# A change to a kernel

A Trainium2 kernel in Tile. Each change is traced through the code before it is run; then its result is given, and at the end why.

## The inputs

From the reference program:

~~~python
D_MODEL = 1024
BATCH = 1
SEQ = 1024
DEPTH = 1
GRID_W = 64
D_MIX = D_MODEL
D_CONV = D_MIX // 2
D_ATTN = D_MIX - D_CONV
HEAD_DIM = 64
N_HEADS = D_ATTN // HEAD_DIM
CONV_WIDTH = 31
NA_ROWS = 8
NA_COLS = 16
D_FF = -(-8 * D_MODEL // (3 * 256)) * 256
D_IN = 2 * D_CONV + 3 * D_ATTN
EPS = 1e-6
kernel_name = "hybrid_conformer_conv_neighbourhood_attn_block"
_drawn_inputs = setup_inputs
def setup_inputs(seed: int = 0) -> dict:
    key = jax.random.key(seed)
    ks = jax.random.split(key, 16)
    f32 = jnp.float32
    n = lambda k, shape, s: (jax.random.normal(k, shape, f32) * s).astype(f32)
    return {
        "x": n(ks[0], (BATCH, SEQ, D_MODEL), 1.0),
        "norm1_g": 1.0 + n(ks[1], (DEPTH, D_MODEL), 0.02),
        "w_in": n(ks[2], (DEPTH, D_MODEL, D_IN), D_MODEL ** -0.5),
        "q_norm_g": 1.0 + n(ks[3], (DEPTH, HEAD_DIM), 0.02),
        "k_norm_g": 1.0 + n(ks[4], (DEPTH, HEAD_DIM), 0.02),
        "rpb": n(ks[5], (DEPTH, N_HEADS, 2 * NA_ROWS - 1, 2 * NA_COLS - 1), 0.1),
        "dw_kernel": n(ks[6], (DEPTH, CONV_WIDTH, D_CONV), CONV_WIDTH ** -0.5),
        "dw_bias": n(ks[7], (DEPTH, D_CONV), 0.02),
        "conv_ln_g": 1.0 + n(ks[8], (DEPTH, D_CONV), 0.02),
        "conv_ln_b": n(ks[9], (DEPTH, D_CONV), 0.02),
        "w_out": n(ks[10], (DEPTH, D_MIX, D_MODEL), D_MIX ** -0.5),
        "norm2_g": 1.0 + n(ks[11], (DEPTH, D_MODEL), 0.02),
        "w_gate": n(ks[12], (DEPTH, D_MODEL, D_FF), D_MODEL ** -0.5),
        "w_up": n(ks[13], (DEPTH, D_MODEL, D_FF), D_MODEL ** -0.5),
        "w_down": n(ks[14], (DEPTH, D_FF, D_MODEL), D_FF ** -0.5),
    }
def setup_inputs(seed=0):
    import zlib
    import numpy as np
    out = dict(_drawn_inputs(seed))
    spreads = {}
    factors = {'norm1_g': 5.151,
     'q_norm_g': 8.0,
     'k_norm_g': 8.0,
     'rpb': 5.783,
     'dw_bias': 11.391,
     'conv_ln_g': 19.796,
     'conv_ln_b': 19.197,
     'norm2_g': 4.093}
    for name, (base, spread) in spreads.items():
        noise = np.random.default_rng([zlib.crc32(name.encode()), seed]).standard_normal(out[name].shape)
        drawn = base * np.exp(spread * noise) if base else spread * noise
        out[name] = __import__('jax').numpy.asarray(drawn.astype(out[name].dtype))
    for name, factor in factors.items():
        out[name] = (out[name] * factor).astype(out[name].dtype)
    return out
~~~

## The kernel

This version passes the check below. Parts that the changes do not touch are left out, as marked.

~~~python
import numpy as np
import concourse.bass as bass
import concourse.tile as tile
from concourse import bacc, bass_utils, mybir
F32 = mybir.dt.float32
F32R = mybir.dt.float32r
AF = mybir.ActivationFunctionType
OP = mybir.AluOpType
PSUM = bass.MemoryType.PSUM
P = 128
D = 1024
S = 1024
KB = D // P
DC = 512
NH = 8
HD = 64
CW = 31
FF = 2816
FB = FF // P
EPS = 1e-6
NEG = -1e30
GW = 64
AR = 12
SIDE = ((16, 17, 18, 19, 20, 21, 22),) * 2 + ((16, 17, 18, 19, 20, 21, 22, 23, 24),) + (tuple(range(16, 28)),)
WIN = ((0, 24, 8), (8, 32, 0), (24, 32, 0), (40, 24, 0))
def layout(v):
    f = {k: np.asarray(a)[0] for k, a in v.items()}
    w_in = f["w_in"]
    ag = w_in[:, :2 * DC].reshape(KB, P, 8, P).transpose(2, 1, 0, 3)
    qkv = w_in[:, 2 * DC:].reshape(4, 2, P, 3, 512).transpose(3, 0, 2, 1, 4)
    gu = np.stack([f["w_gate"], f["w_up"]]).reshape(2, KB, P, FB, P).transpose(3, 0, 2, 1, 4)
    order = [m + h * FB // 2 for m in range(FB // 2) for h in range(2)]
    gs = gu[order[:4]].reshape(4, 2, P, 2, 512)
    wq = f["w_out"].reshape(2, 2, 2, P, 2, 512)[::-1].transpose(0, 4, 1, 3, 2, 5)
    w4 = np.stack([np.concatenate([wq[k, d].ravel(), gs[:, d, :, k].ravel()]) for k in range(2) for d in range(2)])
    wd = f["w_down"].reshape(FB, P, D)
    par = np.concatenate([
        f["norm1_g"].reshape(KB, P).T,
        f["dw_kernel"].reshape(CW, 4, P).transpose(2, 1, 0).reshape(P, 4 * CW),
        f["dw_bias"].reshape(4, P).T,
        f["conv_ln_g"].reshape(4, P).T,
        f["conv_ln_b"].reshape(4, P).T,
        np.concatenate([f["q_norm_g"]] * 2)[:, None],
        np.concatenate([f["k_norm_g"]] * 2)[:, None],
    ], axis=1)
    out = {
        "x": f["x"],
        "xt": f["x"].T.reshape(4, 2, P, 2, 512).transpose(3, 0, 2, 1, 4),
        "ag": ag.reshape(8, P, KB * P),
        "qkv": qkv.reshape(3, 4, P, 1024),
        "w4": w4.reshape(4, 256, 2048),
        "gu": gu.reshape(FB, 2, P, KB * P),
        "wd": wd,
        "g2": f["norm2_g"][None],
        "rpb": f["rpb"],
        "par": par,
    }
    return {k: np.ascontiguousarray(a) for k, a in out.items()}
def body(tc, a):
    from contextlib import ExitStack
    with ExitStack() as ctx:
        build(ctx, tc, a)
def build(ctx, tc, a):
    nc = tc.nc
    pe, act, dve, pool = nc.tensor, nc.scalar, nc.vector, nc.gpsimd
    sb = ctx.enter_context(tc.tile_pool(name="sb", bufs=1))
    ps = ctx.enter_context(tc.tile_pool(name="ps", bufs=1, space=PSUM))
    ctx.enter_context(tc.manual_schedule())
    dr = ctx.enter_context(tc.tile_pool(name="dr", bufs=1, space=bass.MemoryType.DRAM))
    def T(tag, shape, bufs, name, dt=F32):
        return sb.tile(shape, dt, tag=tag, bufs=bufs, name=name)
    def G(name, dt=F32):
        return T("G", [P, 1024], 22, name, dt)
    def R(name):
        return T("R", [P, 1024], 3, name)
    def H(name, dt=F32):
        return T("H", [P, 4096], 6, name, dt)
    def ST(name, dt=F32):
        return T("st", [P, 512], 5, name, dt)
    def SM(name, n=8):
        return T("sm", [P, 8], 16, name)[:, :n]
    def lr(w):
        return w[:, :512], w[:, 512:]
    def mm(name):
        return ps.tile([P, 512], F32, tag="mm", bufs=4, name=name)
    def tp(name):
        return ps.tile([P, 512], F32, tag="tp", bufs=2, name=name)
    def cv(name):
        return ps.tile([P, 1024], F32, tag="cv", bufs=1, name=name)
    def split(hi, lo, src, sub=(pool,)):
        act.copy(hi, src)
        n = src.shape[-1] // len(sub)
        for i, eng in enumerate(sub):
            sl = slice(i * n, (i + 1) * n)
            eng.tensor_tensor(*[w[..., sl] for w in (lo, src, hi.bitcast(F32))], OP.subtract)
    def mac(acc, l, r, start, stop):
        (lh, ll), (rh, rl) = l, r
        pe.matmul(acc, lh, rh, start=start, stop=False, skip_group_check=True)
        pe.matmul(acc, lh, rl, start=False, stop=False, skip_group_check=True)
        pe.matmul(acc, ll, rh, start=False, stop=stop, skip_group_check=True)
    woven = []
    def weave():
        if woven:
            woven.pop(0)()
    def unravel():
        while woven:
            weave()
    chunks, raws = [], {}
    pos = [0, 0]
    def want(src, name, dst, sub=(pool,)):
        chunks.append((src, name, dst, sub))
    def issue():
        if pos[0] < len(chunks):
            src, name, _, _ = chunks[pos[0]]
            raws[pos[0]] = R(name + "r")
            d = raws[pos[0]]
            if len(src.shape) == 3:
                d = d.rearrange("p (k m) -> p k m", k=src.shape[1])
            nc.sync.dma_start(d, src)
            pos[0] += 1
    def take(n=1, ahead=True):
        for _ in range(n):
            i = pos[1]
            while pos[0] <= i:
                issue()
            _, _, dst, sub = chunks[i]
            hi, lo = dst()
            split(hi, lo, raws.pop(i), sub)
            pos[1] += 1
            if ahead and pos[0] < i + 4:
                issue()
    def take_parts(jobs, n=4, sub=pool):
        i = pos[1]
        hi, lo = chunks[i][2]()
        w = 1024 // n
        def part(o):
            sl = slice(o, o + w)
            split(hi[:, sl], lo[:, sl], raws[i][:, sl], (sub,))
            if o + w == 1024:
                raws.pop(i)
                issue()
        pos[1] += 1
        jobs.extend(lambda o=o: part(o) for o in range(0, 1024, w))
    def g_pair(name, into):
        def dst():
            hl = (G(name + "h", F32R), G(name + "l", F32R))
            into.append(hl)
            return hl
        return dst
    wn = {n: [] for n in range(3)}
    wag = {(i, c): [] for i in range(2) for c in range(4)}
    for k2 in range(4):
        want(a["qkv"][1, k2], f"wk{k2}", g_pair(f"wk{k2}", wn[1]), (dve, pool))
    for c in range(4):
        for i in (1, 0):
            want(a["ag"][4 * i + c], f"ag{i}{c}", g_pair(f"ag{i}{c}", wag[i, c]))
    for n in (0, 2):
        for k2 in range(4):
            want(a["qkv"][n, k2], f"w{n}{k2}", g_pair(f"w{n}{k2}", wn[n]))
    BLK = {"B11": 0, "B12": 1, "B21": 2, "B22": 3}
    pw = {n: dr.tile([256, 2048], F32, name=n) for n in ("P1", "P2", "P3", "P4")}
    wq = {}
    def block(n):
        return a["w4"][BLK[n]] if n in BLK else pw[n]
    def sum_steps():
        def copy(n, m):
            return lambda: nc.sync.dma_start(pw[n], block(m))
        def add(n, m):
            return lambda: pool.dma_start(pw[n], block(m), accum_op=OP.add, max_dma_last_dim=2048)
        return [[copy("P1", "B12"), copy("P3", "B12")], [], [add("P1", "B11"), add("P3", "B22")], [],
                [copy("P2", "P1")], [], [add("P2", "B22")], [], [copy("P4", "P2")], [], [add("P4", "B21")]]
    def wq_dst(n, j):
        def dst():
            if j == 0:
                wq[n] = H(f"w{n}", F32R)
            return [wq[n][:, o + j * 1024:o + j * 1024 + 1024] for o in (0, 2048)]
        return dst
    for n in ("B11", "P3", "P4", "P2", "P1", "B21", "B22"):
        for j in range(2):
            want(block(n)[64 * j:64 * j + 64].rearrange("r (h e) -> (r h) e", h=2), f"{n}{j}", wq_dst(n, j))
    hT = [[H(f"hT{h}{w}", F32R).rearrange("p (k s) -> p k s", s=512) for w in range(2)] for h in range(2)]
    x_t, xr = {}, {}
    FIRST, SECOND, ALL = slice(0, 256), slice(256, 512), slice(0, 512)
    def load_x(t):
        x_t[t] = G(f"x{t}")
        nc.sync.dma_start(x_t[t], a["x"][t * P:(t + 1) * P, :])
    def load_xt(h, kp, sl):
        if (h, kp) not in xr:
            xr[h, kp] = G(f"xt{h}{kp}").rearrange("p (k s) -> p k s", s=512)
        nc.sync.dma_start(xr[h, kp][:, :, sl], a["xt"][h, kp][:, :, sl])
    for kp in range(4):
        load_xt(0, kp, FIRST)
# ... lines 193 to 196 left out
    par = T("par", [P, 146], 1, "par")
# ... lines 198 to 202 left out
    eps = T("eps", [P, 1], 1, "eps")
    dve.memset(eps, EPS)
    warm = SM("warm", 1)
# ... lines 206 to 211 left out
    t1 = [dr.tile([NH, 16, 15, ncol], F32, name=f"t1{ty}") for ty, ncol in enumerate((24, 32, 24))]
    tf = {(rh, ty): dr.tile([8, 16, NH, AR * t1[ty].shape[-1]], F32, name=f"tf{rh}{ty}")
          for rh in range(2) for ty in range(3)}
    def rstd_of(ss, scale, name):
        n = ss.shape[-1]
        sd = SM(name + "d", n)
        act.activation(sd, ss, AF.Sqrt, bias=eps, scale=scale)
        r = SM(name + "r", n)
        dve.reciprocal(r, sd)
        return r
    r1 = T("r1", [P, 8], 1, "r1")
    def h_split(h, k, sl):
        src = xr[h, k // 2][:, k % 2, sl]
        hi, lo = [w[:, k, sl] for w in hT[h]]
        act.activation(hi, src, AF.Copy, scale=g1[:, k:k + 1])
        dve.scalar_tensor_tensor(lo, src, g1[:, k:k + 1], hi.bitcast(F32), OP.mult, OP.subtract)
    def bn_sum(t, ss=None):
        st, mv = T("bn", [P, 2, 6], 2, f"sb{t}"), SM(f"sv{t}", 2)
        ss = SM(f"s1{t}", 1) if ss is None else ss
        for i in range(2):
            dve.bn_stats(st[:, i], x_t[t][:, i * 512:(i + 1) * 512])
        dve.bn_aggr(mv, st)
        dve.scalar_tensor_tensor(ss, mv[:, 0:1], mv[:, 0:1], mv[:, 1:2], OP.mult, OP.add)
        return ss, 1.0
    def sq_sum(t):
        ss = SM(f"s1{t}", 1)
        act.activation(cv(f"j{t}"), x_t[t], AF.Square, accum_out=ss)
        return ss, 1.0 / D
    def stats1(t):
        ss, scale = (bn_sum if t % 2 else sq_sum)(t)
        sd = SM(f"sd1{t}", 1)
        act.activation(sd, ss, AF.Sqrt, bias=eps, scale=scale)
        dve.reciprocal(r1[:, t:t + 1], sd)
    rb = []
    def r_rows(h):
        if not rb:
            rb.append(G("rb"))
        pt = tp(f"rb{h}")
        for i in range(4):
            pe.transpose(pt[:, i * P:(i + 1) * P], r1[:, 4 * h + i:4 * h + i + 1].to_broadcast([P, P]), ident)
        dve.tensor_copy(rb[0][:, h * 512:(h + 1) * 512], pt)
    def nat(n, t):
        z = mm(f"z{n}{t}")
        h, o = divmod(t * P, 512)
        for k in range(KB):
            mac(z, [q[:, k, o:o + P] for q in hT[h]],
                [q[:, (k % 2) * 512:(k % 2) * 512 + 512] for q in wn[n][k // 2]], k == 0, k == KB - 1)
            weave()
        return z
    u = []
    def span(t):
        lo, hi = max(0, 15 - t), min(S, S + 15 - t)
        return slice(lo, hi), slice(lo + t - 15, hi + t - 15)
# ... lines 265 to 302 left out
    def side():
        next(sides, None)
    conv = conv_taps()
    def pump(n):
        for _ in range(n):
            if not next(conv, False):
                return
    qT, kT = H("qT").rearrange("p (c s) -> p c s", s=S), H("kT").rearrange("p (c s) -> p c s", s=S)
    def head_sq(n, t, z):
# ... lines 312 to 322 left out
        sd = SM(f"d{n}{t}")
        act.activation(sd, ss, AF.Sqrt, bias=eps, scale=1.0 / HD)
        return sd
    def head_scale(n, t, z, sd):
        r = SM(f"r{n}{t}")
        dve.reciprocal(r, sd)
        dve.tensor_scalar(r, r, r1[:, t:t + 1], None, op0=OP.mult)
        zn = ST(f"zn{n}{t}")
        dve.tensor_tensor(zn.rearrange("p (h d) -> p h d", d=HD), z.rearrange("p (h d) -> p h d", d=HD),
                          r[:, :, None].to_broadcast([P, NH, HD]), OP.mult)
        return zn
    def head_T(n, t, zn):
        pt = tp(f"zt{n}{t}")
        for c in range(4):
            pe.transpose(pt[:, c * P:(c + 1) * P], zn[:, c * P:(c + 1) * P], ident)
        if n == 0:
            q5 = qT.rearrange("p c (h b i j) -> p c h b i j", h=2, b=4, j=16)
            p5 = pt.rearrange("p (c i b j) -> p c i b j", c=4, i=2, j=16)
            for i in range(2):
                act.activation(q5[:, :, t // 4, :, 2 * (t % 4) + i, :], p5[:, :, i], AF.Copy, scale=qgs)
        else:
            act.activation(kT[:, :, t * P:(t + 1) * P], pt.rearrange("p (c s) -> p c s", s=P), AF.Copy, scale=kg)
    vd = dr.tile([S, 512], F32, name="vd")
    def value_out(t, z):
        vs = ST(f"vs{t}")
        act.activation(vs, z, AF.Copy, scale=r1[:, t:t + 1])
        nc.scalar.dma_start(vd[t * P:(t + 1) * P, :], vs)
    pend = []
    def step(post=None, n_taps=4):
        todo = pend[:]
        pend.clear()
        if post is not None:
            pend.append(post)
        behind()
        for f in todo:
            f(n_taps)
        if not todo:
            pump(n_taps)
        side()
    def head_post(n, t, z):
        def f(n_taps):
            sd = head_sq(n, t, z)
            pump(1 if n == 0 else 2)
            zn = head_scale(n, t, z, sd)
            pump(1)
            woven.extend([lambda: None] * 7)
            woven.append(lambda: head_T(n, t, zn))
            if n == 0:
                side()
        return f
    def glu_step(c, h, part, accs, extra=None):
        acc = accs[part] = mm(f"gl{c}{h}{part}")
        w = [q.rearrange("p (k m) -> p k m", m=P) for q in wag[1 - part, c][0]]
        for k in range(KB):
            mac(acc, [q[:, k, :] for q in w], [q[:, k, :] for q in hT[h]], k == 0, k == KB - 1)
            weave()
        if extra:
            extra(0)
        def gate(n_taps):
            sg = accs["sg"] = ST(f"sg{c}{h}")
            row = rb[0][:, h * 512:(h + 1) * 512]
            dve.tensor_tensor(sg, acc, row, OP.mult)
            act.activation(sg, sg, AF.Sigmoid)
            dve.tensor_tensor(sg, sg, row, OP.mult)
            pump(n_taps - 1)
        def val(n_taps):
            if h == 0:
                u.append([G(f"u{c}"), False])
            dve.tensor_tensor(u[c][0][:, h * 512:(h + 1) * 512], acc, accs["sg"], OP.mult)
            u[c][1] = h == 1
            pump(3)
        step((gate, val)[part])
# ... lines 395 to 398 left out
        def fill1(ty):
            n = 15 * t1[ty].shape[-1]
            nc.sync.dma_start(t1[ty].rearrange("h j u b -> (h j) (u b)"), neg[:, :n])
        def fill2(rh, ty):
            n = 3 * AR * t1[ty].shape[-1] if ty != 1 else 2 * AR * 32
            for o in range(0, NH * AR * t1[ty].shape[-1], n):
                w = min(n, NH * AR * t1[ty].shape[-1] - o)
                nc.sync.dma_start(tf[rh, ty].rearrange("i j h c -> (i j) (h c)")[:, o:o + w], neg[:, :w])
        def run(ty, j):
            b0, shift = ((max(j - 8, 0), 15), (j, 7), (min(j, 8), 7))[ty]
            o = b0 - j + shift
            nc.sync.dma_start(t1[ty][:, j, :, b0:b0 + 16], a["rpb"][:, :, o:o + 16])
        def rows_of(rh, ty, i):
            ncol = t1[ty].shape[-1]
            a0 = max(i - 4, 0) if rh == 0 else min(i, 4)
            u0 = a0 - i + (7 if rh == 0 else 3)
            nc.sync.dma_start(tf[rh, ty][i, :, :, a0 * ncol:(a0 + 8) * ncol],
                              t1[ty][:, :, u0:u0 + 8, :].rearrange("h j u b -> j h (u b)"))
# ... lines 417 to 425 left out
    def behind(n=6):
        for _ in range(n):
            if aside_dma:
                aside_dma.pop(0)()
    def project(n, t, post):
        z = nat(n, t)
        step(post(n, t, z))
    zs = [mm(f"z1{t}") for t in range(2)]
    for kp in range(4):
        parts = []
# ... lines 436 to 456 left out
    pend.extend(head_post(1, t, zs[t]) for t in range(2))
# ... lines 458 to 477 left out
    act.activation(ss, ss, AF.Sqrt, bias=eps)
# ... lines 479 to 483 left out
    for t in range(4, 8):
        project(1, t, head_post)
        if t in (4, 6):
            take()
        if t == 4:
            bias_tables()
    for c in range(1, 4):
        for h in range(2):
            accs = {}
            for part in range(2):
                glu_step(c, h, part, accs)
                if c < 3 and part == 0 or c == 3 and (h, part) != (1, 1):
                    take(2 if c == 3 and h == part == 0 else 1)
    steps = sum_steps()
    def aside_sum():
        for f in steps.pop(0) if steps else ():
            f()
    for t in range(8):
        project(0, t, head_post)
        aside_sum()
        if t % 2 == 0:
            take()
    def table(rh, ty):
        n = AR * t1[ty].shape[-1]
        src = tf[rh, ty].rearrange("i j h c -> (i j) (h c)")
        if rh == 0 and ty == 0:
            parts = [(G(f"tab{k}")[:, :n * min(3, NH - 3 * k)], 3 * k) for k in range(3)]
        else:
            parts = [(H(f"tab{rh}{ty}")[:, :NH * n], 0)]
        heads = []
        for w, h0 in parts:
            nc.sync.dma_start(w, src[:, h0 * n:h0 * n + w.shape[-1]])
            heads += [w[:, o:o + n] for o in range(0, w.shape[-1], n)]
        return heads
    vwt, vw = {}, {}
    def load_vw(cb, g):
        c0, ncol, _ = WIN[cb]
        if g % 2 == 0:
            vwt[cb, g // 2] = G(f"vw{cb}{g}").rearrange("p (g d) -> p g d", d=512)
        vw[cb, g] = vwt[cb, g // 2][:4 * ncol, g % 2, :]
        nc.sync.dma_start(vw[cb, g], vd.rearrange("(r c) d -> r c d", c=GW)[g * 4:g * 4 + 4, c0:c0 + ncol, :])
# ... lines 525 to 527 left out
    def score_mm(i):
        s_, hp = divmod(i, 4)
        rh, cb = order[s_]
        t = rh * 4 + cb
        c0, ncol, _ = WIN[cb]
        out = []
        for hh in range(2):
            s = mm(f"s{i}{hh}")[:, :AR * ncol]
            pe.matmul(s, qT[hh * HD:(hh + 1) * HD, hp, t * P:(t + 1) * P],
                      k4[hh * HD:(hh + 1) * HD, hp, rh * 4:rh * 4 + AR, c0:c0 + ncol], start=True, stop=True)
            out.append(s)
        return out
    def score_exp(i, ss):
        s_, hp = divmod(i, 4)
        rh, cb = order[s_]
        n = AR * WIN[cb][1]
        e = es[i] = G(f"e{i}").rearrange("p (h n) -> p h n", h=2)[:, :, :n]
        rs = SM(f"rs{i}", 2)
        for hh in range(2):
            mx = SM(f"mx{i}{hh}", 1)
            dve.tensor_tensor_reduce(out=e[:, hh], in0=ss[hh], in1=tab[rh, cb][2 * hp + hh], scale=-1.0,
                                     scalar=3.0e38, op0=OP.add, op1=OP.min, accum_out=mx)
            act.activation(e[:, hh], e[:, hh], AF.Exp, bias=mx, scale=-1.0, accum_out=rs[:, hh:hh + 1])
        sums[i] = rs
    def score_norm(i):
        rs = sums.pop(i)
        dve.reciprocal(rs, rs)
        for hh in range(2):
            pool.tensor_scalar(es[i][:, hh], es[i][:, hh], rs[:, hh:hh + 1], 1.0, op0=OP.mult, op1=OP.mult)
    def flip(i):
        s_, hp = divmod(i, 4)
        m = 4 * WIN[order[s_][1]][1]
        pp[i] = cv(f"p{i}")
        for hh in range(2):
            pt = pp[i][:, hh * 512:hh * 512 + 384]
            for g in range(3):
                pe.transpose(pt[:m, g * P:(g + 1) * P], es[i][:, hh, g * m:(g + 1) * m], ident)
        pTs[i] = G(f"pT{i}").rearrange("p (n h q) -> p n h q", h=2, q=P)[:m, :3]
    def flip_out(i, hh):
        m = pTs[i].shape[0]
        (dve.tensor_copy, act.copy)[hh](pTs[i][:, :, hh], pp[i][:m, hh * 512:hh * 512 + 384].rearrange(
            "p (n q) -> p n q", q=P))
    def weigh(i):
        s_, hp = divmod(i, 4)
        rh, cb = order[s_]
        if hp == 0:
            os_[s_] = tp(f"o{s_}").rearrange("p (c q) -> p c q", c=4)
        for g in range(3):
            for hh in range(2):
                c = (2 * hp + hh) * HD
                pe.matmul(os_[s_][hh * HD:(hh + 1) * HD, hp], vw[cb, rh + g][:, c:c + HD], pTs[i][:, g, hh],
                          start=g == 0, stop=g == 2)
    rowf, diff, a11 = [], [], {}
    def evac_hi(s_):
        rh, cb = order[s_]
        if rh == 0:
            if not rowf:
                rowf.extend(G(f"rf{j}").rearrange("p (c b q) -> p c b q", c=2, b=4) for j in range(2))
            for j in range(2):
                act.copy(rowf[j][:, :, cb], os_[s_][:, 2 * j:2 * j + 2])
        else:
            a11[cb] = [w.rearrange("p (c q) -> p c q", c=4) for w in lr(G(f"a11{cb}", F32R))]
            act.copy(a11[cb][0], os_[s_])
    def evac_lo(s_, js=(0, 1)):
        rh, cb = order[s_]
        if rh == 0:
            return
        if not diff:
            diff.extend(G(f"df{j}").rearrange("p (c b q) -> p c b q", c=2, b=4) for j in range(2))
        for j in js:
            cs = slice(2 * j, 2 * j + 2)
            hi, lo = [w[:, cs] for w in a11[cb]]
            dve.tensor_tensor(lo, os_[s_][:, cs], hi.bitcast(F32), OP.subtract)
            dve.tensor_tensor(diff[j][:, :, cb], os_[s_][:, cs], rowf[j][:, :, cb], OP.subtract)
    def value(t):
        aside_sum()
        z = nat(2, t)
        step(lambda n_taps: (value_out(t, z), pump(n_taps)))
    jobs = []
    def load_window(cb):
        for g in range(4):
            load_vw(cb, g)
    for t in range(6):
        value(t)
        if t == 2:
            while aside_dma:
                behind()
            tab[0, 0] = table(0, 0)
# ... lines 616 to 620 left out
    s0 = score_mm(0)
# ... lines 622 to 625 left out
    s1 = score_mm(1)
# ... lines 627 to 633 left out
    xd = dr.tile([S, D], F32, name="xd")
    x2, xn, qop = {}, {}, {}
    def lhs(p, c, cb):
        if p == "n1":
            return [w[:, c] for w in a11[cb]]
        q, o = qop[LHS[p]], c * 512 + cb * P
        return [q[:, o:o + P], q[:, 2048 + o:2048 + o + P]]
    LHS = {"n7": "Q3", "n4": "A22", "n6": "Q2", "n5": "Q1", "n2": "A12", "n3": "Q4"}
    RHS = {"n1": "B11", "n7": "P3", "n4": "P4", "n6": "P2", "n5": "P1", "n2": "B21", "n3": "B22"}
    CB = (0, 3, 1, 2)
    def proj(p, cb, acc, cs=range(4), start=True):
        w = wq[RHS[p]]
        for c in cs:
            mac(acc, lhs(p, c, cb), [w[:, o + c * 512:o + c * 512 + 512] for o in (0, 2048)],
                start and c == 0, c == 3)
            weave()
    def q_split(n, f, j, eng):
        if j == 0:
            qop[n] = H(n, F32R)
        split(*[qop[n][:, o + j * 1024:o + j * 1024 + 1024] for o in (0, 2048)],
              f[j].rearrange("p c b q -> p (c b q)"), (eng,))
    wide = []
    def four(name):
        n = len(wide)
        wide.append(lr(cv(name)) if n % 4 == 0 else wide[n - 1] if n % 4 == 1 else None)
        return wide[n][n % 4] if n % 4 < 2 else tp(name)
    def conv_T(t):
        y = four(f"y{t}")
        for c in range(4):
            pe.transpose(y[:, c * P:(c + 1) * P], u[c][0][:, t * P:(t + 1) * P], ident)
        return y
    cs = {}
    def conv_stats(t, y):
        st6, mv, sd = SM(f"bs{t}", 6), SM(f"bm{t}", 2), SM(f"bd{t}", 1)
        dve.bn_stats(st6, y)
        dve.bn_aggr(mv, st6)
        act.activation(sd, mv[:, 1:2], AF.Sqrt, bias=eps)
        cs[t] = y, mv, sd
        if 1 <= t <= 4:
            conv_scale(t - 1)
        if t >= 4:
            conv_scale(t)
    def conv_scale(t):
        y, mv, sd = cs.pop(t)
        r = SM(f"br{t}", 1)
        dve.reciprocal(r, sd)
        if t % 2 == 0:
            xx = G(f"xh{t}")
            xh.extend([xx[:, :512], xx[:, 512:]])
        if t >= 6:
            dve.tensor_scalar(xh[t], y, mv[:, 0:1], r, op0=OP.subtract, op1=OP.mult)
        else:
            nb = SM(f"bb{t}", 1)
            dve.scalar_tensor_tensor(nb, mv[:, 0:1], -1.0, r, OP.mult, OP.mult)
            act.activation(xh[t], y, AF.Identity, bias=nb, scale=r)
    def conv_silu(h, c):
        y = four(f"z{h}{c}")
        for i in range(4):
            pe.transpose(y[:, i * P:(i + 1) * P], xh[4 * h + i][:, c * P:(c + 1) * P], ident)
        act.activation(y, y, AF.Silu, bias=lnb[:, c:c + 1], scale=lng[:, c:c + 1])
        n = ("A22", "A12")[h]
        if c == 0:
            qop[n] = H(n, F32R)
        tiles = lambda w: w.rearrange("p (b i j) -> p i b j", b=4, j=16)
        hi, lo = [tiles(qop[n][:, o + c * 512:o + c * 512 + 512]) for o in (0, 2048)]
        y4 = y.rearrange("p (i b j) -> p i b j", b=4, j=16)
        split(hi, lo, y4, (dve,))
        d, r = [tiles(w[c // 2][:, c % 2].rearrange("p b q -> p (b q)")) for w in (diff, rowf)]
        dve.tensor_tensor(d, y4, d, OP.subtract if h else OP.add)
        if h == 0:
            dve.tensor_tensor(r, r, y4, OP.subtract)
    def rows(ap, t):
        rh, cb = divmod(t, 4)
        return ap.rearrange("(h i w) d -> h i w d", h=2, w=GW)[rh, :, cb * 16:cb * 16 + 16, :]
    def load_x2(t):
        x2[t] = G(f"x2{t}")
        nc.sync.dma_start(x2[t], rows(a["x"], t))
    def put(t, d, acc, op=OP.add, eng=dve):
        w = x2[t][:, d * 512:(d + 1) * 512]
        eng.tensor_tensor(w, w, acc, op)
    xh, pb = [], {}
    def fill(*cs):
        if 0 not in pb:
            act.activation(warm, eps, AF.Sqrt)
            pb[0] = mm("n10")
        proj("n1", 0, pb[0], cs)
    def read(p, cb):
        acc = pb[cb]
        if p == "n1":
            put(4 + cb, 0, acc)
            put(4 + cb, 1, acc, OP.subtract)
        elif p == "n7":
            put(cb, 1, acc, OP.subtract)
            put(cb, 0, acc)
        elif p in ("n4", "n6"):
            put(cb, 0, acc, OP.add if p == "n4" else OP.subtract)
        elif p == "n5":
            put(cb, 1, acc)
            put(4 + cb, 1, acc)
            norm2(cb)
        elif p == "n2":
            put(4 + cb, 0, acc)
        else:
            put(4 + cb, 1, acc)
            norm2(4 + cb)
    for i in range(2, 32 + 2):
        if i == 5:
            tab[0, 1] = tab[0, 2] = table(0, 1)
        if i == 9:
            tab[1, 1] = tab[1, 2] = table(1, 1)
        if i in (6, 12):
            load_window(i // 6)
        if i in (14, 22):
            take_parts(jobs)
        if i < 32:
            ss = score_mm(i)
        if i >= 32:
            fill(*((0, 1) if i == 32 else (2,)))
        if i < 33:
            score_norm(i - 1)
        flip(i - 2)
        flip_out(i - 2, 1)
        if i < 32:
            score_exp(i, ss)
        flip_out(i - 2, 0)
        if i > 2:
            weigh(i - 3)
            if i % 4 == 2:
                evac_hi(i // 4 - 1)
            elif i > 6 and i % 4 in (0, 3):
                evac_lo((i + 1) // 4 - 2, (0,) if i % 4 == 3 else (1,))
        if jobs and i % 4 < 2:
            jobs.pop(0)()
    fill(3)
    sd2 = {}
    def norm2(t):
        nc.sync.dma_start(xd[t * P:(t + 1) * P, :], x2[t])
        ss = SM(f"s2{t}", 1)
        act.activation(cv(f"jk{t}"), x2[t], AF.Square, accum_out=ss)
        sd2[t] = SM(f"r2{t}d", 1)
        act.activation(sd2[t], ss, AF.Sqrt, bias=eps, scale=1.0 / D)
    def norm2_out(t):
        r = SM(f"r2{t}r", 1)
        dve.reciprocal(r, sd2[t])
        xn[t] = G(f"xn{t}")
        dve.scalar_tensor_tensor(xn[t], x2[t], r, g2b, OP.mult, OP.mult)
    HK, QF = KB // 2, FB // 2
    raws2, top, tsum = {}, {}, {}
    ms = [m + h * QF for m in range(QF) for h in range(2)]
    SRC = {"m6": "P2", "m5": "P1", "m7": "P3", "m3": "B22", "m4": "P4"}
    firsts = [(i, None) for i in range(4)] + [(p, pr) for pr in range(2) for p in SRC]
    queue = firsts + [(i, j) for i in range(4, FB) for j in range(2)]
    def next_raw():
        if queue:
            n, j = key = queue.pop(0)
            raws2[key] = R(f"gu{n}{j}")
            if n in SRC:
                src = block(SRC[n])[128 + 64 * j:192 + 64 * j].rearrange("(i r) (h e) -> (r h) i e", i=2, h=4)
                nc.sync.dma_start(raws2[key].rearrange("p (i e) -> p i e", i=2), src)
            else:
                nc.sync.dma_start(raws2[key], a["gu"][ms[n], j or 0])
    def t_sums(i, ns):
        (b11, b21), (b12, b22) = lr(raws2[i, 0]), lr(raws2[i, 1])
        for n in ns:
            if n in (1, 3):
                tsum[i, n // 2] = G(f"ts{i}{n}")
            p1, p2 = lr(tsum[i, 0])
            o, l, r = ((p1, b11, b12), (p2, p1, b22), (None, b12, b22), (None, p2, b21))[n - 1]
            dve.tensor_tensor(lr(tsum[i, 1])[n - 3] if o is None else o, l, r, OP.add)
    ORDER = ("m1", "m6", "m2", "m5", "m7", "m3", "m4")
    products = [(i, p) for k in (0, 2) for p in ("m1", "m2") for i in (k, k + 1)]
# ... lines 805 to 808 left out
        for _ in range(n):
# ... lines 810 to 828 left out
    sn, sop, xT = {}, {}, {}
    def s_sum(t, ns, eng):
        (x11, x12), (x21, x22) = lr(xT[t]), lr(xT[t + 4])
        for n in ns:
# ... lines 833 to 844 left out
    s4 = []
    def s_rows(n, t):
        return {"S1": lambda: sn[t][:, :512], "S2": lambda: sn[t][:, 512:], "S3": lambda: xT[t + 4][:, :512],
                "A22": lambda: xT[t + 4][:, 512:]}[n]()
    def s_split(n, t, eng=dve):
        if n == "S4":
            if t == 0:
# ... lines 852 to 862 left out
    def turn(t, j):
# ... lines 864 to 869 left out
        if j == 0:
            xT[t] = G(f"xT{t}")
        w = lr(xT[t])[j]
        if t < 4:
            hi, lo = [q[:, 4 * j:4 * j + 4, t * P:(t + 1) * P] for q in h2]
            p3 = pt.rearrange("p (k s) -> p k s", s=P)
            act.copy(hi, p3)
            act.copy(w, pt)
            rest.append(lambda: dve.tensor_tensor(lo, p3, hi.bitcast(F32), OP.subtract))
        else:
            act.copy(w, pt)
    g2b = G("g2b")
    nc.sync.dma_start(g2b, a["g2"].to_broadcast([P, D]))
    skip = lambda: None
    cs = {}
    def T_(t):
        return lambda: conv_stats(t, conv_T(t))
    def weaves(n, **at):
        row = [[] for _ in range(n)]
        for k, fs in at.items():
            row[int(k[1:])].extend(fs if isinstance(fs, (list, tuple)) else [fs])
        woven.extend(lambda fs=fs: [f() for f in fs] for fs in row)
    def QS(n, f, j, eng):
        return lambda: q_split(n, f, j, eng)
    def C(h, c):
        return lambda: conv_silu(h, c)
    def N(t):
        return lambda: norm2_out(t)
    def U(t, j):
        return lambda: turn(t, j)
    def SS(t, *ns, eng=dve):
        return lambda: s_sum(t, ns, eng)
    def SP(n, t, eng=dve):
        return lambda: s_split(n, t, eng)
    lo2 = lambda: rest.pop(0)()
    def group(p, cbs=CB):
        for cb in cbs:
            more = p in ("n7", "n5")
            if not more:
                pb[cb] = mm(f"{p}{cb}")
            proj(p, cb, pb[cb], start=not more)
            read(p, cb)
    for cb in CB:
        load_x2(4 + cb)
    conv_stats(0, conv_T(0))
    weaves(12, s0=lambda: (weigh(31), evac_hi(7), evac_lo(7)), s1=T_(1), s2=T_(2), s3=[T_(3), lambda: read("n1", 0)],
           s4=QS("Q3", diff, 0, pool), s5=T_(4), s6=take, s7=T_(5), s8=QS("Q3", diff, 1, pool), s9=T_(6), s10=take, s11=T_(7))
    group("n1", CB[1:])
    for cb in CB:
        load_x2(cb)
    act.activation(warm, eps, AF.Silu)
    weaves(16, s1=C(0, 0), s3=take, s4=C(0, 1), s7=C(0, 2), s9=QS("Q2", diff, 0, pool), s10=C(0, 3), s11=take, s13=C(1, 0),
           s15=QS("Q2", diff, 1, pool))
    group("n7")
    weaves(16, s0=C(1, 1), s2=take, s3=C(1, 2), s6=C(1, 3), s8=QS("Q1", rowf, 0, pool), s10=take, s11=QS("Q1", rowf, 1, dve))
    group("n4")
    weaves(16, s0=take, s1=QS("Q4", diff, 0, dve), s4=QS("Q4", diff, 1, pool), s6=take)
    group("n6")
    weaves(16, s1=take, s6=take, s9=N(0), s13=N(3))
    group("n5")
    for _ in range(3):
        next_raw()
    weaves(16, s0=take, s1=[N(1), U(0, 0)], s2=U(0, 1), s3=[lo2, lo2], s4=U(3, 0), s5=[U(3, 1), N(2)], s6=[lo2, lo2],
           s7=U(1, 0), s8=U(1, 1), s9=[lo2, lo2, prep], s10=[U(2, 0), take], s11=U(2, 1), s12=[lo2, lo2], s13=prep)
    group("n2")
    weaves(16, s3=prep, s7=prep, s9=N(4), s12=U(4, 0), s13=[U(4, 1), N(7)], s15=SS(0, 1, 2))
    group("n3")
    sop["A11"], sop["A12"] = ([[w[:, o + k] for k in range(HK)] for w in h2] for o in (0, HK))
    plan = {
        0: dict(s0=U(7, 0), s1=[U(7, 1), N(5)], s2=SP("S2", 0), s3=SS(3, 1, 2)),
        1: dict(s0=U(5, 0), s1=[U(5, 1), N(6)], s2=SP("S2", 3), s3=SS(1, 1, 2)),
        2: dict(s0=U(6, 0), s1=[U(6, 1), lambda: act.activation(warm, eps, AF.Silu)], s2=SP("S2", 1), s3=SS(2, 1, 2)),
        3: dict(s0=SP("S2", 2), s2=SP("S1", 0), s3=SP("S1", 3)),
        4: dict(s0=SP("S1", 1), s1=SP("S1", 2), s2=SS(0, 3), s3=SS(3, 3)),
        5: dict(s0=SS(1, 3), s1=SS(2, 3), s2=SS(0, 4, eng=pool), s3=SS(3, 4, eng=pool)),
        6: dict(s0=SS(1, 4, eng=pool), s1=SS(2, 4, eng=pool), s3=SP("S3", 0)),
        7: dict(s1=SP("S3", 3), s3=SP("S3", 1)),
        8: dict(s1=SP("S3", 2)),
        9: dict(s1=SP("S4", 0), s3=SP("S4", 1)),
        10: dict(s1=SP("S4", 2)),
# ... lines 950 to 953 left out
    sd = dr.tile([QF, P, 7 * 512], F32, name="sd")
    LEFT = {"m1": "A11", "m2": "A12", "m3": "S4", "m4": "A22", "m5": "S1", "m6": "S2", "m7": "S3"}
    gt, bank, sl, u2, late = {}, {}, {}, {}, []
    def product(i, p):
        w = {"m1": "A", "m2": "A", "m7": "D", "m4": "D"}.get(p, "B")
        if p in ("m1", "m6", "m7"):
            bank[i, w] = (tp if w == "D" else mm)(f"{w}{i}")
        acc, (th, tl), s = bank[i, w], top.pop((i, p)), sop[LEFT[p]]
        for k in range(HK):
            mac(acc, [q[:, k * P:(k + 1) * P] for q in (th, tl)], [s[h][k] for h in range(2)],
                k == 0 and p in ("m1", "m6", "m7"), k == HK - 1)
            weave()
        return acc
# ... lines 967 to 992 left out
            def f():
                dve.tensor_tensor(r, acc, r, OP.mult)
                keep(i, 1, r)
# ... lines 996 to 1008 left out
            def f(n):
                o, x, y, op = ((s1, g21, g22, OP.add), (s2, s1, g11, OP.subtract),
                               (s3, g11, g21, OP.subtract), (s4, g12, s2, OP.subtract))[n]
                dve.tensor_tensor(o, x, y, op)
                if n in (1, 3):
                    nc.sync.dma_start(sd[k][:, n // 2 * 1024:n // 2 * 1024 + 1024], q[n // 2])
            extra.extend(lambda n=n: f(n) for n in range(4))
    seen, extra = set(), []
    SEQ = ("m1", "m2", "m6", "m5", "m7", "m3", "m4")
    COL = {"m1": 4, "m2": 5, "m6": 1, "m5": 0, "m7": 2, "m3": 3, "m4": 6}
    items = [(p, k) for p in SEQ for k in range(QF)]
    wd, sraw, blk, t2, ops, om = {}, {}, {}, {}, {}, {}
    def load_wd(k, h):
        if k not in wd:
            wd[k] = G(f"wd{k}")
        nc.sync.dma_start(wd[k][:, h * 512:(h + 1) * 512], a["wd"][k, :, h * 512:(h + 1) * 512])
# ... lines 1025 to 1039 left out
    def t2_at(k):
        if 0 not in t2:
            t2[0] = H("t2")
        return (t2[0] if k < 8 else om["m1"])[:, k % 8 * 512:k % 8 * 512 + 512]
# ... lines 1044 to 1060 left out
        src = {"m1": lambda: w1[:, :512], "m2": lambda: w2[:, :512], "m3": lambda: w2[:, 512:],
               "m4": lambda: w2[:, :512], "m5": lambda: w1[:, :512], "m7": lambda: w1[:, 512:],
               "m6": lambda: t2_at(k)}[p]()
# ... lines 1064 to 1067 left out
    def prep_items(n):
        for _ in range(n):
            prep_item(n_prep[0])
            n_prep[0] += 1
# ... lines 1072 to 1090 left out
    GA = [mm(f"A{t}d") for t in range(4)]
    GB = [tp("B0d"), tp("B1d"), *lr(cv("B2d"))]
    res = {}
    def load_res(p, t):
        tok, d = {"m2": (0, 0), "m3": (0, 1), "m4": (1, 0), "m7": (1, 1)}[p]
        res[p, t] = ST(f"res{p}{t}")
        nc.sync.dma_start(res[p, t], xd[(4 * tok + t) * P:(4 * tok + t + 1) * P, d * 512:(d + 1) * 512])
    def store(p, t, w):
        tok, d = {"m2": (0, 0), "m3": (0, 1), "m4": (1, 0), "m7": (1, 1)}[p]
        (nc.scalar if p == "m4" else nc.sync).dma_start(
            rows(a["out"], 4 * tok + t)[:, :, d * 512:(d + 1) * 512], w)
    def quarter(w, o, t):
        return w[:, o + t * 512:o + t * 512 + 512]
# ... lines 1104 to 1122 left out
    def add_res(p, t):
        w = {"m7": quarter(om["u"], 2048, t), "m3": quarter(om["m1"], 2048, t), "m4": quarter(om["u"], 0, t)}[p]
        pool.tensor_tensor(w, w, res[p, t], OP.add)
    def down(n, t):
        p, k = items[n]
        acc, q = (GA if p in ("m1", "m2", "m7", "m4") else GB)[t], ops[n]
        mac(acc, [q[:, h, t * P:(t + 1) * P] for h in range(2)], [q[:, 2 + h] for h in range(2)],
            k == 0 and p in ("m1", "m6", "m7"), k == QF - 1)
# ... lines 1131 to 1153 left out
def kernel(**inputs):
    arrays = layout(inputs)
    nc = bacc.Bacc("TRN2", target_bir_lowering=False, num_devices=1)
    aps, ins = {}, {}
    for k, v in arrays.items():
        ins[f"in_{k}"] = v
        aps[k] = nc.dram_tensor(f"in_{k}", v.shape, mybir.dt.from_np(v.dtype), kind="ExternalInput").ap()
    aps["out"] = nc.dram_tensor("out_0_dram", (S, D), F32, kind="ExternalOutput").ap()
    with tile.TileContext(nc) as tc:
        body(tc, aps)
    r = bass_utils.run_bass_kernel_spmd(nc, [ins], core_ids=[0])
    return r.results[0]["out_0_dram"][None]
~~~

## The check

Each version is built for the chip and then run in the instruction-level simulator with its race detector on. The run must end, and the outputs must be finite and agree with the reference within bounds. A version can fail by a data race, a semaphore race, a deadlock, NaN or inf, wrong values, a read of memory that it has not written, or a refusal by the build. The simulator fills memory that was never written with NaN and refuses most reads of bytes that still belong to an earlier tile. Tile gives a tile its slot at its first write; tiles of one tag take their slots in the order in which the code first writes them, while other ready work may be reordered; a deadlock over slots is found when the kernel is built.

## Change 1, to the kernel above

~~~diff
--- before.py
+++ after.py
@@ -32,7 +32,8 @@
     order = [m + h * FB // 2 for m in range(FB // 2) for h in range(2)]
     gs = gu[order[:4]].reshape(4, 2, P, 2, 512)
     wq = f["w_out"].reshape(2, 2, 2, P, 2, 512)[::-1].transpose(0, 4, 1, 3, 2, 5)
-    w4 = np.stack([np.concatenate([wq[k, d].ravel(), gs[:, d, :, k].ravel()]) for k in range(2) for d in range(2)])
+    pairs = [(k, d) for k in range(2) for d in range(2)]
+    w4, g4 = [np.stack(w) for w in ([wq[k, d] for k, d in pairs], [gs[:, d, :, k] for k, d in pairs])]
     wd = f["w_down"].reshape(FB, P, D)
     par = np.concatenate([
         f["norm1_g"].reshape(KB, P).T,
@@ -48,7 +49,8 @@
         "xt": f["x"].T.reshape(4, 2, P, 2, 512).transpose(3, 0, 2, 1, 4),
         "ag": ag.reshape(8, P, KB * P),
         "qkv": qkv.reshape(3, 4, P, 1024),
-        "w4": w4.reshape(4, 256, 2048),
+        "w4": w4.reshape(4, P, 2048),
+        "g4": g4.reshape(4, P, 2048),
         "gu": gu.reshape(FB, 2, P, KB * P),
         "wd": wd,
         "g2": f["norm2_g"][None],
@@ -158,17 +160,20 @@
         for k2 in range(4):
             want(a["qkv"][n, k2], f"w{n}{k2}", g_pair(f"w{n}{k2}", wn[n]))
     BLK = {"B11": 0, "B12": 1, "B21": 2, "B22": 3}
-    pw = {n: dr.tile([256, 2048], F32, name=n) for n in ("P1", "P2", "P3", "P4")}
+    pw = {(w, n): dr.tile([P, 2048], F32, name=f"{w}{n}") for w in ("w4", "g4") for n in ("P1", "P2", "P3", "P4")}
     wq = {}
-    def block(n):
-        return a["w4"][BLK[n]] if n in BLK else pw[n]
-    def sum_steps():
-        def copy(n, m):
-            return lambda: nc.sync.dma_start(pw[n], block(m))
-        def add(n, m):
-            return lambda: pool.dma_start(pw[n], block(m), accum_op=OP.add, max_dma_last_dim=2048)
-        return [[copy("P1", "B12"), copy("P3", "B12")], [], [add("P1", "B11"), add("P3", "B22")], [],
-                [copy("P2", "P1")], [], [add("P2", "B22")], [], [copy("P4", "P2")], [], [add("P4", "B21")]]
+    def block(w, n):
+        return a[w][BLK[n]] if n in BLK else pw[w, n]
+    def sum_steps(w, parts):
+        h = P // parts
+        def put_(n, m, i):
+            return lambda: nc.sync.dma_start(pw[w, n][i * h:i * h + h], block(w, m)[i * h:i * h + h])
+        def add(n, m, i):
+            return lambda: pool.dma_start(pw[w, n][i * h:i * h + h], block(w, m)[i * h:i * h + h], accum_op=OP.add,
+                                          max_dma_last_dim=2048)
+        return [f(n, m, i) for n, l, r in (("P3", "B12", "B22"), ("P1", "B12", "B11"), ("P2", "P1", "B22"),
+                                           ("P4", "P2", "B21"))
+                for f, m in ((put_, l), (add, r)) for i in range(parts)]
     def wq_dst(n, j):
         def dst():
             if j == 0:
@@ -177,7 +182,7 @@
         return dst
     for n in ("B11", "P3", "P4", "P2", "P1", "B21", "B22"):
         for j in range(2):
-            want(block(n)[64 * j:64 * j + 64].rearrange("r (h e) -> (r h) e", h=2), f"{n}{j}", wq_dst(n, j))
+            want(block("w4", n)[64 * j:64 * j + 64].rearrange("r (h e) -> (r h) e", h=2), f"{n}{j}", wq_dst(n, j))
     hT = [[H(f"hT{h}{w}", F32R).rearrange("p (k s) -> p k s", s=512) for w in range(2)] for h in range(2)]
     x_t, xr = {}, {}
     FIRST, SECOND, ALL = slice(0, 256), slice(256, 512), slice(0, 512)
@@ -494,13 +499,18 @@
                 glu_step(c, h, part, accs)
                 if c < 3 and part == 0 or c == 3 and (h, part) != (1, 1):
                     take(2 if c == 3 and h == part == 0 else 1)
-    steps = sum_steps()
+    steps = sum_steps("w4", 2)
+    late_steps = sum_steps("g4", 1)
     def aside_sum():
-        for f in steps.pop(0) if steps else ():
-            f()
+        if steps:
+            steps.pop(0)()
+    def gate_sum(n=1):
+        for _ in range(n):
+            late_steps.pop(0)()
     for t in range(8):
         project(0, t, head_post)
-        aside_sum()
+        if t % 2:
+            aside_sum()
         if t % 2 == 0:
             take()
     def table(rh, ty):
@@ -600,7 +610,8 @@
             dve.tensor_tensor(lo, os_[s_][:, cs], hi.bitcast(F32), OP.subtract)
             dve.tensor_tensor(diff[j][:, :, cb], os_[s_][:, cs], rowf[j][:, :, cb], OP.subtract)
     def value(t):
-        aside_sum()
+        if t % 2:
+            aside_sum()
         z = nat(2, t)
         step(lambda n_taps: (value_out(t, z), pump(n_taps)))
     jobs = []
@@ -652,40 +663,27 @@
             qop[n] = H(n, F32R)
         split(*[qop[n][:, o + j * 1024:o + j * 1024 + 1024] for o in (0, 2048)],
               f[j].rearrange("p c b q -> p (c b q)"), (eng,))
-    wide = []
+    wide = [None] * 3
     def four(name):
         n = len(wide)
         wide.append(lr(cv(name)) if n % 4 == 0 else wide[n - 1] if n % 4 == 1 else None)
         return wide[n][n % 4] if n % 4 < 2 else tp(name)
     def conv_T(t):
-        y = four(f"y{t}")
+        y = mm(f"y{t}")
         for c in range(4):
             pe.transpose(y[:, c * P:(c + 1) * P], u[c][0][:, t * P:(t + 1) * P], ident)
         return y
-    cs = {}
-    def conv_stats(t, y):
-        st6, mv, sd = SM(f"bs{t}", 6), SM(f"bm{t}", 2), SM(f"bd{t}", 1)
+    def conv_norm(t):
+        y = conv_T(t)
+        st6, mv, r, nb = SM(f"bs{t}", 6), SM(f"bm{t}", 2), SM(f"br{t}", 1), SM(f"bb{t}", 1)
         dve.bn_stats(st6, y)
         dve.bn_aggr(mv, st6)
-        act.activation(sd, mv[:, 1:2], AF.Sqrt, bias=eps)
-        cs[t] = y, mv, sd
-        if 1 <= t <= 4:
-            conv_scale(t - 1)
-        if t >= 4:
-            conv_scale(t)
-    def conv_scale(t):
-        y, mv, sd = cs.pop(t)
-        r = SM(f"br{t}", 1)
-        dve.reciprocal(r, sd)
+        act.activation(r, mv[:, 1:2], AF.Ln, bias=eps)
+        act.activation(r, r, AF.Exp, scale=-0.5)
+        dve.scalar_tensor_tensor(nb, mv[:, 0:1], -1.0, r, OP.mult, OP.mult)
         if t % 2 == 0:
-            xx = G(f"xh{t}")
-            xh.extend([xx[:, :512], xx[:, 512:]])
-        if t >= 6:
-            dve.tensor_scalar(xh[t], y, mv[:, 0:1], r, op0=OP.subtract, op1=OP.mult)
-        else:
-            nb = SM(f"bb{t}", 1)
-            dve.scalar_tensor_tensor(nb, mv[:, 0:1], -1.0, r, OP.mult, OP.mult)
-            act.activation(xh[t], y, AF.Identity, bias=nb, scale=r)
+            xh.extend(lr(G(f"xh{t}")))
+        act.activation(xh[t], y, AF.Identity, bias=nb, scale=r)
     def conv_silu(h, c):
         y = four(f"z{h}{c}")
         for i in range(4):
@@ -714,7 +712,6 @@
     xh, pb = [], {}
     def fill(*cs):
         if 0 not in pb:
-            act.activation(warm, eps, AF.Sqrt)
             pb[0] = mm("n10")
         proj("n1", 0, pb[0], cs)
     def read(p, cb):
@@ -743,8 +740,10 @@
             tab[1, 1] = tab[1, 2] = table(1, 1)
         if i in (6, 12):
             load_window(i // 6)
-        if i in (14, 22):
+        if i in (10, 15, 20, 25):
             take_parts(jobs)
+        if i % 3 == 1 and steps:
+            aside_sum()
         if i < 32:
             ss = score_mm(i)
         if i >= 32:
@@ -756,6 +755,11 @@
         if i < 32:
             score_exp(i, ss)
         flip_out(i - 2, 0)
+        if i % 3 == 0 and i < 27:
+            conv_norm(i // 3 - 1)
+        if i == 33:
+            act.activation(warm, eps, AF.Silu)
+            conv_silu(0, 0)
         if i > 2:
             weigh(i - 3)
             if i % 4 == 2:
@@ -788,7 +792,7 @@
             n, j = key = queue.pop(0)
             raws2[key] = R(f"gu{n}{j}")
             if n in SRC:
-                src = block(SRC[n])[128 + 64 * j:192 + 64 * j].rearrange("(i r) (h e) -> (r h) i e", i=2, h=4)
+                src = block("g4", SRC[n])[64 * j:64 * j + 64].rearrange("(i r) (h e) -> (r h) i e", i=2, h=4)
                 nc.sync.dma_start(raws2[key].rearrange("p (i e) -> p i e", i=2), src)
             else:
                 nc.sync.dma_start(raws2[key], a["gu"][ms[n], j or 0])
@@ -882,8 +886,6 @@
     nc.sync.dma_start(g2b, a["g2"].to_broadcast([P, D]))
     skip = lambda: None
     cs = {}
-    def T_(t):
-        return lambda: conv_stats(t, conv_T(t))
     def weaves(n, **at):
         row = [[] for _ in range(n)]
         for k, fs in at.items():
@@ -911,27 +913,32 @@
             read(p, cb)
     for cb in CB:
         load_x2(4 + cb)
-    conv_stats(0, conv_T(0))
-    weaves(12, s0=lambda: (weigh(31), evac_hi(7), evac_lo(7)), s1=T_(1), s2=T_(2), s3=[T_(3), lambda: read("n1", 0)],
-           s4=QS("Q3", diff, 0, pool), s5=T_(4), s6=take, s7=T_(5), s8=QS("Q3", diff, 1, pool), s9=T_(6), s10=take, s11=T_(7))
+    weaves(12, s0=lambda: (weigh(31), evac_hi(7), evac_lo(7)), s1=QS("Q3", diff, 0, pool), s3=lambda: read("n1", 0),
+           s4=QS("Q3", diff, 1, pool), s6=C(0, 1), s10=take)
     group("n1", CB[1:])
     for cb in CB:
         load_x2(cb)
-    act.activation(warm, eps, AF.Silu)
-    weaves(16, s1=C(0, 0), s3=take, s4=C(0, 1), s7=C(0, 2), s9=QS("Q2", diff, 0, pool), s10=C(0, 3), s11=take, s13=C(1, 0),
-           s15=QS("Q2", diff, 1, pool))
+    gate_sum(2)
+    weaves(16, s1=C(0, 2), s5=take, s9=C(0, 3), s13=QS("Q2", diff, 0, pool))
     group("n7")
-    weaves(16, s0=C(1, 1), s2=take, s3=C(1, 2), s6=C(1, 3), s8=QS("Q1", rowf, 0, pool), s10=take, s11=QS("Q1", rowf, 1, dve))
+    gate_sum(2)
+    weaves(16, s0=C(1, 0), s2=QS("Q2", diff, 1, pool), s4=take, s6=C(1, 1), s9=take, s12=QS("Q1", rowf, 0, pool))
     group("n4")
-    weaves(16, s0=take, s1=QS("Q4", diff, 0, dve), s4=QS("Q4", diff, 1, pool), s6=take)
+    gate_sum()
+    weaves(16, s0=C(1, 2), s2=take, s5=C(1, 3), s7=QS("Q1", rowf, 1, pool), s10=take, s13=QS("Q4", diff, 0, pool))
     group("n6")
-    weaves(16, s1=take, s6=take, s9=N(0), s13=N(3))
+    gate_sum()
+    weaves(16, s1=take, s3=QS("Q4", diff, 1, pool), s6=take, s9=N(0), s13=N(3))
     group("n5")
+    gate_sum()
+    while pos[0] < len(chunks):
+        issue()
     for _ in range(3):
         next_raw()
     weaves(16, s0=take, s1=[N(1), U(0, 0)], s2=U(0, 1), s3=[lo2, lo2], s4=U(3, 0), s5=[U(3, 1), N(2)], s6=[lo2, lo2],
            s7=U(1, 0), s8=U(1, 1), s9=[lo2, lo2, prep], s10=[U(2, 0), take], s11=U(2, 1), s12=[lo2, lo2], s13=prep)
     group("n2")
+    gate_sum()
     weaves(16, s3=prep, s7=prep, s9=N(4), s12=U(4, 0), s13=[U(4, 1), N(7)], s15=SS(0, 1, 2))
     group("n3")
     sop["A11"], sop["A12"] = ([[w[:, o + k] for k in range(HK)] for w in h2] for o in (0, HK))
~~~

### Trace

1. The hunks, in order.
 - `layout`: the packed `w4` (4, 256, 2048) becomes `w4` and `g4`, each (4, 128, 2048).
 - `pw`, `block`, `sum_steps`: eight DRAM tiles keyed `(w, n)`, and a flat list of copy and accumulate steps, split by rows.
 - `want(block("w4", n)...)`: the same 64-row halves from the smaller array.
 - `aside_sum` / `gate_sum`: one step per call. `project(0, t)` and `value(t)` call it for odd t only.
 - `wide = [None] * 3`; `conv_T` moves to tag `mm`; `conv_norm` replaces `conv_stats`/`conv_scale` (tags `sm`, `G`; Ln and Exp).
 - `fill`: loses its Sqrt warm-up.
 - Score loop: `take_parts` at i = 10, 15, 20, 25; `aside_sum` at i % 3 == 1; `conv_norm` at i % 3 == 0; `conv_silu(0, 0)` at i == 33.
 - `next_raw`: reads `g4` rows.
 - Weave tables: new places for `C`, `QS` and `take`; `gate_sum` calls; a closing `issue` loop.

2. Layout. `wq[k, d]` has shape (2, 2, P, 512), that is 262144 elements, which is 128 x 2048. Each `gs[:, d, :, k]` is (4, 128, 512), the same count. The old rows 0..127 and 128..255 become the two arrays. `[128 + 64 * j:192 + 64 * j]` becomes `[64 * j:64 * j + 64]` of `g4`. The indices agree.

3. Are the w4 sums traced before the reads that use them? With parts = 2 there are 16 steps in the order P3 copy 0, copy 1, add 0, add 1, then the same for P1, P2, P4. Q projections at t = 1, 3, 5, 7 run steps 0..3. Chunks are numbered wk 0-3, ag 4-11, n=0 12-15, n=2 16-19, B11 20-21, P3 22-23, P4 24-25, P2 26-27, P1 28-29, B21 30-31, B22 32-33. `take` of chunk 19 at t = 6 can issue up to chunk 22 (`pos[0] < i + 4`). Chunk 22 reads P3 rows 0:64, whose add 0 ran at t = 5. It is in time by at least one trip.

4. The later w4 steps. `value` at t = 1, 3, 5 runs three; the loop beyond t = 5 is partly left out, and a call there for t = 7 would make four. On that count eight remain, at i = 4, 7, ..., 25, and the P4 adds fall at 22 and 25. The loop offers i = 4..31, ten trips, so one missing call is absorbed in number. Chunk 24 (P4 rows 0:64) is issued when chunk 22's last part runs. That is i = 33 by step 6, after every `aside_sum` of the loop. Rows 0:64 were finished at i = 22, so even a one-step lag leaves add 0 in time.

5. Gate sums. `sum_steps("g4", 1)` gives 8 steps. The calls take 2 + 2 + 1 + 1 + 1 + 1 = 8, so `late_steps.pop(0)` never meets an empty list. P2 is complete before `group("n5")`, ahead of the three `next_raw` calls that fetch keys 0, 1, 2. P4 is complete before `group("n3")`. The body of `prep` is left out, so the later fetches are not counted. DMAs on different queues have no order of their own; the Trainium skill says a dependent DMA must wait on the first one's semaphore, and Tile builds those waits from the accesses in traced order.

6. Are all the parts queued by `take_parts` run? Each call appends four jobs, 16 in all. They are consumed only by the unchanged `if jobs and i % 4 < 2: jobs.pop(0)()`. From i = 10 to 33 the trips that qualify are 12, 13, 16, 17, 20, 21, 24, 25, 28, 29, 32, 33, which makes twelve. Chunk 20 uses 12-17, chunk 21 uses 20-25, chunk 22 uses 28-33. The four jobs of chunk 23 are left over, and no later printed line drains `jobs`.

7. What does chunk 23 write? It is P3 with j = 1: `wq["P3"][:, 1024:2048]` and `[:, 3072:4096]`. `take_parts` has already advanced `pos[1]` past it, so the woven `take` in n1 starts at 24. The takes that follow are 24 (n1), 25 (n7), 26-27, 28-29, 30-31, 32-33, and none returns to 23. `group("n7")` calls `proj("n7", ...)`, whose operands at c = 2 are `w[:, 1024:1536]` and `w[:, 3072:3584]`. Nothing has written those bytes under that tile; an H slot of six may still hold older data there. This fails on every schedule.

8. `conv_norm`. For i = 3, 6, ..., 24 the argument is 0..7, so all eight `xh` halves exist before i = 33; `lr(G(...))` appends two per even t. `y` uses one of four `mm` banks between score pairs. Ln then Exp with scale -0.5 gives (var + eps)^-0.5 and writes SBUF `r`. The Identity activation reads PSUM and takes [P, 1] operands. `u` must be finished by then; `conv_taps` and `side_taps` are left out, but the loop printed never pumped them and the old `conv_T(0)` came straight after it. These operands are legal.

9. `conv_silu(0, 0)` at i = 33: which PSUM slot, and are its inputs ready? `len(wide)` is 3, so `four` gives a `tp` tile. The two `tp` slots hold o6 and o7; o6's last reads are those of `evac_hi(6)` at i = 30, so a slot frees. The next call has n = 4 and takes `cv`. There is no deadlock here.

10. The same call also reads `diff`. With c = 0, `d = tiles(diff[0][:, 0]...)` spans all four column blocks, 512 elements, and `dve.tensor_tensor(d, y4, d, OP.add)` reads every one. Each block is written by `evac_lo(s_)` for rh = 1. The loop reaches only s_ = 6; `evac_lo(7)` sits in slot `s0` of the weave for n1, traced after the loop, because `weigh(31)` is there too. `order` is left out, but `evac_lo` for rh = 1 reads `rowf` of its own cb, so the last unit has rh = 1 and owns one block of `diff`.

11. So could that block have been written earlier by anything else? Only `evac_lo` and `conv_silu` write `diff`. At i = 33 one 128-column block of `diff[0][:, 0]` is unwritten when the DVE add reads it. Algebra would mend the value later: `evac_lo(7)` overwrites it with o - (rowf - y4), which equals o - rowf + y4. The read itself still happens first, in DVE program order, in a G slot whose bytes were an earlier tile's or never written.

12. Remaining weave tables, briefly. C(0,1) at n1 s6 follows `evac_lo(7)` at s0. Q3's splits at s1 and s4 precede C(0,1), but Q3 is taken from `diff` at s1 for j = 0 after `conv_silu(0, 0)` has already added y to channel 0, where the old order split Q3 before any C. Q3 for channel 0 therefore hangs on the same trick: its blocks hold o - rowf + y instead of o - rowf, a wrong value on finite data, later than step 10's read.

13. Ranking. First met is the read of the unwritten `diff` block at i = 33, certain in traced order. Next comes the Q3 operand with y included. Third is the half of `wq["P3"]` that chunk 23 never fills, read in n7 on every schedule. Two of the three are reads of bytes not written under their tile, and the earliest is one of them. The forecast is a refused read of unwritten or stale memory.

Verdict before the run: it reads memory that it has not written, or goes out of bounds (chance of passing: 3 in 100).

### Result

The version read memory that it had not written, or went out of bounds.

~~~text
RuntimeError: Attempt to read data for sbuf tensor df0_2520 (id: 345) accessed memory that's potentially conflicting with
  - w21h_1522 (line 73, 
~~~

## Trying a fix

Steps 10 and 11 found it: df0_2520 is `diff[0]`, read by `conv_silu(0, 0)` before `evac_lo(7)`; w21h_1522, a G weight tile (line 73), last held the bytes. The message is cut there. Steps 12 and 7 name the Q3 order and chunk 23, mended too.

~~~diff
--- before.py
+++ after.py
@@ -760,5 +760,4 @@
         if i == 33:
             act.activation(warm, eps, AF.Silu)
-            conv_silu(0, 0)
         if i > 2:
             weigh(i - 3)
@@ -770,4 +769,6 @@
             jobs.pop(0)()
     fill(3)
+    while jobs:
+        jobs.pop(0)()
     sd2 = {}
     def norm2(t):
@@ -915,5 +916,5 @@
         load_x2(4 + cb)
     weaves(12, s0=lambda: (weigh(31), evac_hi(7), evac_lo(7)), s1=QS("Q3", diff, 0, pool), s3=lambda: read("n1", 0),
-           s4=QS("Q3", diff, 1, pool), s6=C(0, 1), s10=take)
+           s4=QS("Q3", diff, 1, pool), s5=C(0, 0), s6=C(0, 1), s10=take)
     group("n1", CB[1:])
     for cb in CB:
~~~

At s5 every block of `diff` is written and both Q3 splits are traced, so Q3 excludes y. The drain runs chunk 23's four parts before n7 and issues chunk 25, leaving two raws for three R slots. Q3 now takes its H slot before A22, with four slots likely free. G pressure is unchanged. The left-out `prep` and `aside_sum` calls are the remaining risk; a pass is likelier than not. Chance of passing: 77 in 100.

The patched version passed the check.

The run confirms that the three hunks together pass the check; none was tested alone, and the patched version was not run on a chip. The patch cures the fault and gives up one part of the change: `conv_silu(0, 0)` no longer runs in the score loop. "last held the bytes" says more than the message, which has "potentially conflicting with". The four free H slots and the left-out `prep` and `aside_sum` calls were guesses.

## Why change 1 failed

The rule, from the check: most reads of bytes that still belong to an earlier tile are refused. A later write to the block does not excuse the read. Before the change, `C(0, 0)` stood at `s1` of the n7 weave, after `evac_lo(7)` and both Q3 splits in n1, so the order in the code protected the add.

On a chip the stale sum alone would vanish: `evac_lo(7)` rewrites that block. But the same early add puts y into channel 0 before `QS("Q3", diff, 0, pool)`, so Q3, and the output, would be wrong (from the code, not run).

The trace in hindsight. The forecast was right. Step 10 decided it, with step 11.

Step 2 is false in "`wq[k, d]` has shape (2, 2, P, 512)": the transpose gives (2, P, 2, 512). The count 262144 stands. Step 1 is false in "one step per call" for `gate_sum`: `gate_sum(2)` runs two steps. Step 5 counts them rightly.

Steps 6, 7 and 12 hold when recounted from the code, but the failing run stopped before their faults could show. The patched version mends both and passed, which does not test either alone.

Step 4 guessed a t = 7 `value` call in left-out lines. Step 8 left open whether `u` is finished; the patched version keeps `conv_norm` in the loop and passed, so `u` was ready there.

To carry over. When a read-modify-write over several blocks of a tile is moved earlier, list the writer of each block and check that the last one, often parked in a later weave slot, and every reader wanting the old value come before it.
